# A change to a kernel

A Trainium2 kernel in Tile for eight cores. Each change is traced through the code before it is run; then its result is given, and at the end why.

## The inputs

From the reference program:

~~~python
D_MODEL = 1024
BATCH = 1
SEQ = 1024
DEPTH = 1
N_META = 16
GRID_W = 64
EPS = 1e-6
MLA_HEADS = 8
MLA_NOPE = 128
MLA_ROPE = 64
MLA_V = 128
MLA_Q_RANK = 256
MLA_KV_RANK = 256
MLA_WIDTH = MLA_HEADS * MLA_V
ROPE_BASE = 10000.0
Q_BLOCK = 128
NA_HEADS = 16
NA_HEAD_DIM = 64
NA_WIDTH = NA_HEADS * NA_HEAD_DIM
NA_WIN_R = 8
NA_WIN_C = 16
D_INNER = MLA_WIDTH + NA_WIDTH
IN_SIZES = (MLA_Q_RANK, MLA_KV_RANK, MLA_ROPE, MLA_WIDTH, NA_WIDTH, NA_WIDTH, NA_WIDTH, NA_WIDTH)
D_IN_PROJ = sum(IN_SIZES)
kernel_name = "hybrid_mla_neighbourhood_attention_encoder_layer"
_drawn_inputs = setup_float32
def setup_float32(seed: int = 0) -> dict:
    key = jax.random.key(0)
    ks = jax.random.split(key, 20)
    f32 = jnp.float32
    def nrm(k, shape, scale):
        return jax.random.normal(k, shape, f32) * scale
    def gain(k, shape):
        return 1.0 + 0.05 * jax.random.normal(k, shape, f32)
    return {
        "x": jax.random.normal(ks[0], (BATCH, SEQ, D_MODEL), f32),
        "meta_tokens": nrm(ks[1], (N_META, D_MODEL), 1.0),
        "norm_w": gain(ks[2], (DEPTH, D_MODEL)),
        "w_in": nrm(ks[3], (DEPTH, D_MODEL, D_IN_PROJ), D_MODEL ** -0.5),
        "q_lat_norm_w": gain(ks[4], (DEPTH, MLA_Q_RANK)),
        "kv_lat_norm_w": gain(ks[5], (DEPTH, MLA_KV_RANK)),
        "w_uq": nrm(ks[6], (DEPTH, MLA_Q_RANK, MLA_HEADS * (MLA_NOPE + MLA_ROPE)), MLA_Q_RANK ** -0.5),
        "w_ukv": nrm(ks[7], (DEPTH, MLA_KV_RANK, MLA_HEADS * (MLA_NOPE + MLA_V)), MLA_KV_RANK ** -0.5),
        "mla_qn_w": gain(ks[8], (DEPTH, MLA_NOPE)),
        "mla_qpe_w": gain(ks[9], (DEPTH, MLA_ROPE)),
        "mla_kn_w": gain(ks[10], (DEPTH, MLA_NOPE)),
        "mla_kpe_w": gain(ks[11], (DEPTH, MLA_ROPE)),
        "na_q_norm_w": gain(ks[12], (DEPTH, NA_HEAD_DIM)),
        "na_k_norm_w": gain(ks[13], (DEPTH, NA_HEAD_DIM)),
        "na_rel_bias": nrm(ks[14], (DEPTH, NA_HEADS, 2 * NA_WIN_R - 1, 2 * NA_WIN_C - 1), 0.5),
        "na_meta_bias": nrm(ks[15], (DEPTH, NA_HEADS, N_META), 0.5),
        "w_out": nrm(ks[16], (DEPTH, D_INNER, D_MODEL), D_INNER ** -0.5),
    }
def setup_float32(seed=0):
    import zlib
    import numpy as np
    out = dict(_drawn_inputs(seed))
    spreads = {}
    factors = {'norm_w': 7.907,
     'q_lat_norm_w': 8.0,
     'kv_lat_norm_w': 8.0,
     'mla_qn_w': 8.0,
     'mla_qpe_w': 8.0,
     'mla_kn_w': 8.0,
     'mla_kpe_w': 8.0,
     'na_q_norm_w': 8.0,
     'na_k_norm_w': 8.0,
     'na_meta_bias': 5.907}
    for name, (base, spread) in spreads.items():
        noise = np.random.default_rng([zlib.crc32(name.encode()), seed]).standard_normal(out[name].shape)
        drawn = base * np.exp(spread * noise) if base else spread * noise
        out[name] = jnp.asarray(drawn.astype(out[name].dtype))
    for name, factor in factors.items():
        out[name] = (out[name] * factor).astype(out[name].dtype)
    return out
def setup_inputs():
    return {k: jnp.asarray(v).astype(jnp.bfloat16) for k, v in setup_float32(0).items()}
~~~

## The kernel

This version passes the check below. Parts that the changes do not touch are left out, as marked.

~~~python
import numpy as np
import ml_dtypes
import concourse.bass as bass
from concourse import mybir
from concourse import replica_groups as RG
from contextlib import ExitStack
ALU = mybir.AluOpType
AF = mybir.ActivationFunctionType
AX = mybir.AxisListType
BF = mybir.dt.bfloat16
FH = mybir.dt.float16
F32 = mybir.dt.float32
EPS = 1e-6
ALL = [list(range(8))]
# ... lines 15 to 29 left out
    ident = np.eye(128)
# ... lines 31 to 35 left out
    c0 = np.clip(c - 8, 0, 48)
# ... lines 37 to 47 left out
def kernel(tc, ins, outs):
# ... lines 49 to 60 left out
    with ExitStack() as st:
        cp = st.enter_context(tc.sbuf_pool(name="const", bufs=1))
        wk = st.enter_context(tc.sbuf_pool(name="work", bufs=3))
        sm = st.enter_context(tc.sbuf_pool(name="small", bufs=8))
# ... lines 65 to 69 left out
        def S(shape=(128, 512)):
            return sp_.tile(list(shape), F32, name="s")
        def O(shape):
            return op_.tile(list(shape), F32, name="o")
        def TP(dt):
            return tpp.tile([128, 8, 128], dt, name="tp")
# ... lines 76 to 78 left out
        E = mybir.EngineType
        manual = tc.manual_schedule(engines={E.PE, E.DVE, E.Activation, E.Pool, E.SP})
        manual.__enter__()
        x_own = T([128, 1024], BF, "x_own")
# ... lines 83 to 86 left out
        ident = const[:, 0:128]
        identh = const[:, 128:256].bitcast(FH)
# ... lines 89 to 117 left out
        rope_q = T([128, 8, 128], F32, "rope_q")
# ... lines 119 to 123 left out
        late1.append(sdma(out=rope_q[:], in_=rope_d[16:1040, :].rearrange("(t p) c -> p t c", p=128)))
        wo = T([128, 16, 1024], BF, "wo")
# ... lines 126 to 131 left out
        for i, nm_ in ((6, "na_q_norm_w"), (7, "na_k_norm_w")):
# ... lines 133 to 141 left out
        NP = 4
        PNI = [T([128, 640], BF, f"pni{i}") for i in range(NP)]
        PNE = [T([128, 640], BF, f"pne{i}") for i in range(NP)]
        PM = [T([128, 1152], BF, f"pm{i}") for i in range(2)]
        Vm = T([128, 9, 129], BF, "Vm")
        qpe = T([128, 8, 128], FH, "qpe")
        rrel = T([64, 2, 16], BF, "rrel")
        lw = T([128, 5], F32, "lw")
        kTz = T([128, 2, 1040], FH, "kTz")
        Vna = T([128, 8, 2, 65], BF, "Vna")
        Vx = T([128, 5, 2, 65], BF, "Vx")
        gT = [T([128, 1024], BF, f"gT{i}") for i in range(2)]
        th = T([128, 512], F32, "th")
        qkn = T([128, 9, 256], FH, "qkn")
        jkn = [T([128, 4, 65], F32, f"jkn{i}") for i in range(2)]
        jkm = [T([128, 3, 129], F32, f"jkm{i}") for i in range(2)]
# ... lines 158 to 179 left out
        def rsq(dst, src, n, p=128, eps=True):
            t_ = sm.tile([128, 4], F32, name="ln_t")
            nc.scalar.activation(t_[0:p, 0:n], src, AF.Ln, bias=epsT[0:p, :] if eps else 0.0)
            nc.scalar.activation(dst, t_[0:p, 0:n], AF.Exp, scale=-0.5)
        sndh = T([128, 8, 128], FH, "sndh")
        hT = T([128, 8, 8, 128], FH, "hT")
# ... lines 186 to 217 left out
        every = T([128, 8, 5, 128], FH, "every")
        msn = T([128, 5, 16], FH, "msn")
        with tc.collective(replica_groups=ALL, shared_outs=[hT[:], every[:]], sems=2) as cc:
            inc = cc.remote_dma_broadcast_einops(hT[:], sndh[:], remote_sem=cc.sems[0], repeat="R p a f -> S p R a f")
            cc.wait_inc(cc.sems[0], inc, acquire=[hT[:]])
# ... lines 223 to 233 left out
            def rope_w(dst, tab, w, n, eng=nc.vector):
                p = tab.shape[0]
                eng.tensor_tensor(dst[:, :, 0:64], tab[:, :, 0:64], w.unsqueeze(1).to_broadcast([p, n, 64]), op=ALU.mult)
                eng.tensor_tensor(dst[:, :, 64:96], tab[:, :, 64:96],
                                        w[:, 32:64].unsqueeze(1).to_broadcast([p, n, 32]), op=ALU.mult)
                eng.tensor_tensor(dst[:, :, 96:128], tab[:, :, 96:128],
                                        w[:, 0:32].unsqueeze(1).to_broadcast([p, n, 32]), op=ALU.mult)
            def rope_apply(dst, src, tab, p, n, eng=nc.vector):
                t1 = cp.tile([128, n, 64], F32, name=f"rope1_{n}", tag=f"rope1_{n}")
                t2 = cp.tile([128, n, 64], F32, name=f"rope2_{n}", tag=f"rope2_{n}")
                eng.tensor_tensor(t1[0:p], src, tab[:, :, 0:64], op=ALU.mult)
                eng.tensor_tensor(t2[0:p, :, 0:32], src[:, :, 32:64], tab[:, :, 64:96], op=ALU.mult)
                eng.tensor_tensor(t2[0:p, :, 32:64], src[:, :, 0:32], tab[:, :, 96:128], op=ALU.mult)
                eng.tensor_tensor(dst, t1[0:p], t2[0:p], op=ALU.add)
# ... lines 248 to 250 left out
            def lat_mm(lhs, p, with_q):
                pb = S()
                pk = O([128, 64])
                c0 = 0 if with_q else 256
# ... lines 255 to 258 left out
            def lat_stats(pb, pk, p, with_q):
                ms = T([128, 3], F32, f"lat_ms{p}")
                tot = T([128, 3], F32, f"lat_tot{p}")
                jk = wk.tile([128, 256], F32, name="jk256")
                i0 = 0 if with_q else 1
                for i, (src, n) in enumerate([(pb[0:p, 0:256], 256), (pb[0:p, 256:512], 256), (pk[0:p], 64)]):
                    if i >= i0:
                        sq = nc.scalar.activation(jk[0:p, 0:n], src, AF.Square, scale=n ** -0.5, accum_out=ms[0:p, i:i + 1])
                rsq(tot[0:p, i0:3], ms[0:p, i0:3], 3 - i0, p)
                return tot, sq
            def lat_norm(pb, pk, tot, p, ropetab, with_q):
                ln = T([128, 640], FH, f"lat_n{p}")
                nc.vector.memset(ln[0:p, 576:640], 0.0)
                nc.scalar.activation(ln[0:p, 256:512], pb[0:p, 256:512], AF.Copy, scale=tot[0:p, 1:2])
                kp = T([128, 1, 64], F32, f"kp{p}")
                nc.vector.tensor_scalar(kp[0:p, 0, :], pk[0:p], tot[0:p, 2:3], None, ALU.mult)
                if with_q:
                    nc.vector.tensor_scalar(ln[0:p, 0:256], pb[0:p, 0:256], tot[0:p, 0:1], None, ALU.mult)
                rope_apply(ln[0:p, 512:576].unsqueeze(1), kp[0:p], ropetab, p, 1)
                return ln
            def lat_tr(ln, p, dst, with_q):
                tp = TP(FH)
                b0 = 0 if with_q else 2
                for i in range(b0, 5):
                    nc.tensor.transpose(tp[:, i, 0:p], ln[0:p, i * 128:(i + 1) * 128], identh[0:p, 0:p])
                return nc.vector.tensor_tensor(dst[:, b0:5, :], tp[:, b0:5, 0:p],
                                               lw[:, b0:5].unsqueeze(2).to_broadcast([128, 5 - b0, p]), op=ALU.mult)
            X = T([128, 32, 64], BF, "X")
            def toep_mm(q):
                pb = S([128, 16, 32])
                for kc in range(16):
                    o = 63 - (q * 16 + kc)
                    nc.tensor.matmul(pb[:, kc, :], lhsT=anti[:, o:o + 128], rhs=rrel[:].rearrange("p a b -> p (a b)"), start=True, stop=True)
                return pb
            def toep_ev(q, pb):
                nc.vector.tensor_tensor(X[:, :, q * 16:(q + 1) * 16].rearrange("p a k -> p k a"), pb[:],
                                        mask[:, q * 16:(q + 1) * 16].unsqueeze(2).to_broadcast([128, 16, 32]), op=ALU.add)
            pb, pk = lat_mm(sndh, 128, True)
            late_memsets()
            hm_ = h_norm(xm[:], 16, ssqm)
            tpb = [toep_mm(0), toep_mm(1)]
            tot, sq = lat_stats(pb, pk, 128, True)
            for d in late0:
                after(sq, d)
            toep_ev(0, tpb[0])
            ln = lat_norm(pb, pk, tot, 128, rope_own[:], True)
            toep_ev(1, tpb[1])
            h_transpose(hm_, 16, hm)
            ev = lat_tr(ln, 128, snd, True)
            for d in late1:
                after(ev, d)
            inc = cc.remote_dma_broadcast_einops(every[:], snd[:], remote_sem=cc.sems[1], repeat="R p a f -> S p R a f")
            cc.wait_inc(cc.sems[1], inc, acquire=[every[:]])
        tpb = [toep_mm(2), toep_mm(3)]
        toep_ev(2, tpb[0])
        toep_ev(3, tpb[1])
        pb, pk = lat_mm(hm, 16, False)
        tot, sq = lat_stats(pb, pk, 16, False)
        ln = lat_norm(pb, pk, tot, 16, rmw[:], False)
        lat_tr(ln, 16, msn, False)
        Xf = X[:].rearrange("p (h i) k -> p h (i k)", h=2)
        XI = T([128, 2, 592], BF, "XI")
        for hh in range(2):
            nc.gpsimd.tensor_copy(XI[:, hh, 0:576], Xf[:, hh, 3 * 64:12 * 64])
            nc.gpsimd.tensor_copy(XI[:, hh, 576:592], mb[:, hh, :])
            nc.gpsimd.memset(XI[0:64, hh, 512:576], -30000.0)
            nc.gpsimd.memset(XI[64:128, hh, 0:64], -30000.0)
        qT = T([128, 1024], FH, "qT")
        qnT = T([128, 1024], FH, "qnT")
        qpT = T([128, 1024], FH, "qpT")
        knT = T([128, 1040], FH, "knT")
        mq = T([128, 9, 2, 128], FH, "mq")
        qpr = T([128, 8, 64], F32, "qpr")
        yT = [sndh[:].bitcast(BF), h_[:].bitcast(BF).rearrange("p (a b) -> p a b", b=128)]
        yr = [T([128, 8, 128], BF, f"yr{i}") for i in range(2)]
        smx = T([128, 8, 16], F32, "smx")
# ... lines 335 to 371 stand in the diff
            def cp(self):
# ... lines 373 to 388 stand in the diff
                                        self.pb[0:p, 0:256].rearrange("p (a b) -> p a b", b=64),
                                        self.r[0:p].unsqueeze(2).to_broadcast([p, 4, 64]), op=ALU.mult)
# ... lines 391 to 408 stand in the diff
                    return
# ... lines 410 to 428 stand in the diff
                self.pb = pb = S([128, 448])
                if t < 8:
                    for b in range(2):
                        nc.tensor.matmul(pb[:, 0:192], lhsT=src[:, b, :], rhs=wuq[:, b, :], start=b == 0, stop=b == 1)
                for b in range(2):
                    mm = nc.tensor.matmul(pb[0:p, 192:448], lhsT=src[:, 2 + b, 0:p], rhs=wukv[:, b, :], start=b == 0, stop=b == 1)
                if t == 0:
                    for d in late2:
                        after(mm, d)
# ... lines 438 to 444 stand in the diff
                else:
                    nc.scalar.activation(jk[0:p, 1, 0:128], pb[0:p, 192:320], AF.Square)
            def red(self):
                p, jk = self.p, self.jk
                self.ms = ms = sm.tile([128, 4], F32, name="ms4")
                if self.t < 8:
                    nc.vector.tensor_reduce(ms[:, 0:3], jk[:], AX.X, ALU.add)
                else:
# ... lines 453 to 681 stand in the diff
~~~

## The check

Each version is built for the chip and then run in the instruction-level simulator with its race detector on. The run must end, and the outputs must be finite and agree with the reference within bounds. A version can fail by a data race, a semaphore race, a deadlock, NaN or inf, wrong values, a read of memory that it has not written, or a refusal by the build. The simulator fills memory that was never written with NaN and refuses most reads of bytes that still belong to an earlier tile. Tile gives a tile its slot at its first write; tiles of one tag take their slots in the order in which the code first writes them, while other ready work may be reordered; a deadlock over slots is found when the kernel is built.

## Change 1, to the kernel above

~~~diff
--- before.py
+++ after.py
@@ -335,37 +335,101 @@
         nmx = T([128, 8], F32, "nmx")
         vmeta = T([16, 2, 64], BF, "vmeta")
         EDGE = {0: 7, 1: 5, 6: 3, 7: 1}
-        cnt = {"i": 0, "e": 0, "m": 0}
+        cnt = {"i": 0, "e": 0, "m": 0, "jkn": 0, "jkm": 0}
         flat = lambda ap: ap.rearrange("p a b -> p (a b)")
+        OPS = {}
+        CAP = dict(s=4, tp=2, op=2, sb=3, ptn=3, ptm=3, y=3, pi=4, pe=4, pm=2, jkn=2, jkm=2, th=1)
+        class Op:
+            def __init__(self, name, eng, dur, fn, deps, alloc, use):
+                self.name, self.eng, self.dur, self.fn = name, eng, dur, fn
+                self.deps = [d if isinstance(d, tuple) else (d, None) for d in deps]
+                self.alloc, self.use = alloc, use
+                OPS[name] = self
         class Unit:
-            def a(self): pass
-            def b0(self): pass
-            def b1(self): pass
-            def c(self): pass
-            def dp(self): pass
-            def dn(self): pass
-            def sq(self): pass
-            def red(self): pass
-            def cp(self): pass
-            def le(self): pass
-            def dq(self): pass
-            def ta(self): pass
-            def tc_(self): pass
-            def dv(self): pass
-            def e(self): pass
-            def f(self): pass
+            def op(self, key, eng, dur, deps=(), alloc=(), use=(), fn=None):
+                nm = self.nm_
+                own = lambda h: nm + "/" + h
+                deps = [(d if isinstance(d, tuple) else d if "." in d else nm + "." + d) for d in deps]
+                Op(nm + "." + key, eng, dur, fn or getattr(self, key), deps,
+                   [(a.split(":")[0], own(a.split(":")[1])) for a in alloc],
+                   [own(u) for u in use] + [own(a.split(":")[1]) for a in alloc])
+        def schedule(ops, start):
+            prio = {o.name: i for i, o in enumerate(ops)}
+            uses = {}
+            for o in ops:
+                for h in o.use:
+                    uses[h] = uses.get(h, 0) + 1
+            freed, log = {}, {p: [] for p in CAP}
+            fin, begin = {}, {}
+            queues = {e: [o for o in ops if o.eng == e] for e in "PAVG"}
+            free = {e: start for e in "PAVG"}
+            now, left = start, len(ops)
+            while left:
+                nxt = []
+                for e in "PAVG":
+                    if free[e] > now + 1e-9:
+                        nxt.append(free[e])
+                        continue
+                    for o in queues[e]:
+                        t = 0.0
+                        for d, lat in o.deps:
+                            if d not in fin:
+                                t = None
+                                break
+                            if lat is None:
+                                lat = 0.03 if OPS[d].eng == e == "P" else 0.15
+                            t = max(t, fin[d] + lat)
+                        if t is None:
+                            continue
+                        for p, h in o.alloc:
+                            k = len(log[p]) - CAP[p]
+                            if k >= 0:
+                                if uses[log[p][k]]:
+                                    t = None
+                                    break
+                                t = max(t, freed[log[p][k]] + 0.15)
+                        if t is None:
+                            continue
+                        if t > now + 1e-9:
+                            nxt.append(t)
+                            continue
+                        begin[o.name], fin[o.name] = now, now + o.dur
+                        free[e] = now + o.dur
+                        nxt.append(free[e])
+                        for p, h in o.alloc:
+                            log[p].append(h)
+                        for h in o.use:
+                            uses[h] -= 1
+                            freed[h] = max(freed.get(h, 0), fin[o.name])
+                        queues[e].remove(o)
+                        left -= 1
+                        break
+                assert nxt, [(e, [o.name for o in queues[e]][:4]) for e in "PAVG"]
+                now = min(nxt)
+            return sorted(ops, key=lambda o: (begin[o.name], prio[o.name])), begin, fin
         class InQKV(Unit):
             def __init__(self, t):
                 self.t, self.p = t, (128 if t < 8 else 16)
+                self.nm_ = f"I{t}"
+                self.op("a", "P", 1.62, alloc=["s:pb"])
+                self.op("sq", "A", 0.264, ["a"], ["jkn:jk"], ["pb"])
+                self.op("cp", "A", 0.158, ["a"], use=["pb"])
+                self.op("red", "V", 0.34, ["sq"], use=["jk"])
+                self.op("ln", "A", 0.1, ["red"])
+                self.op("ex", "A", 0.1, ["ln"])
+                self.op("dn", "V", 0.335, ["ex"], use=["pb"])
+                if t >= 4:
+                    self.op("vx", "G", 0.92 if t == 8 else 0.23, ["cp"])
             def a(self):
                 self.pb = S()
                 for k in range(8):
                     l = hT[:, self.t, k, :] if self.t < 8 else hm[:, k, :]
                     nc.tensor.matmul(self.pb[0:self.p, 0:384], lhsT=l, rhs=wn[:, k, 0:384], start=k == 0, stop=k == 7)
             def sq(self):
-                t, p, pb = self.t, self.p, self.pb
-                jk = self.jk = jkn[t % 2]
-                nc.scalar.activation(jk[0:p, :, 0:64], pb[0:p, 0:256].rearrange("p (a b) -> p a b", b=64), AF.Square)
+                p = self.p
+                self.jk = jkn[cnt["jkn"] % 2]
+                cnt["jkn"] += 1
+                nc.scalar.activation(self.jk[0:p, :, 0:64], self.pb[0:p, 0:256].rearrange("p (a b) -> p a b", b=64), AF.Square)
             def red(self):
                 self.ms = sm.tile([128, 4], F32, name="ms4")
                 nc.vector.tensor_reduce(self.ms[0:self.p], self.jk[0:self.p], AX.X, ALU.add)
@@ -373,16 +437,22 @@
                 t = self.t
                 v = self.pb[0:self.p, 256:384].rearrange("p (h d) -> p h d", h=2)
                 nc.scalar.copy(Vna[:, t, :, 0:64] if t < 8 else vmeta[:], v)
+            def vx(self):
+                t = self.t
                 if t == 8:
                     for i in range(4):
                         nc.gpsimd.tensor_copy(Vx[64:80, i, :, 0:64], vmeta[:])
                     nc.gpsimd.tensor_copy(Vx[0:16, 4, :, 0:64], vmeta[:])
-                elif t >= 4:
+                else:
                     nc.gpsimd.tensor_copy(Vx[0:64, t - 4, :, :], Vna[0:64, t, :, :])
-            def le(self):
+            def ln(self):
+                p = self.p
+                self.lt = sm.tile([128, 4], F32, name="ln_t")
+                nc.scalar.activation(self.lt[0:p], self.ms[0:p], AF.Ln)
+            def ex(self):
                 p = self.p
                 self.r = sm.tile([128, 4], F32, name="r4")
-                rsq(self.r[0:p], self.ms[0:p], 4, p, eps=False)
+                nc.scalar.activation(self.r[0:p], self.lt[0:p], AF.Exp, scale=-0.5)
             def dn(self):
                 t, p = self.t, self.p
                 nc.vector.tensor_tensor(qkn[0:p, t, :].rearrange("p (a b) -> p a b", b=64),
@@ -391,18 +461,28 @@
         class InG(Unit):
             def __init__(self, half, q):
                 self.half, self.q = half, q
+                self.nm_ = f"G{half}{q}"
+                self.op("a", "P", 2.15, GDEP, ["s:pg"])
+                self.op("th_", "A", 0.5 + (1.3 if half == 0 and q == 0 else 0), ["a"] + LNS, ["th:th"], ["pg"])
+                self.op("g", "V", 0.6, ["th_"], use=["pg", "th"])
             def a(self):
                 self.pg = S()
                 c0 = 512 - self.half * 128
                 for k in range(8):
                     nc.tensor.matmul(self.pg[:], lhsT=wn[:, k, c0:c0 + 128], rhs=hT[:, self.q * 4:self.q * 4 + 4, k, :], start=k == 0, stop=k == 7)
-            def c(self):
+            def th_(self):
                 nc.scalar.activation(th[:], self.pg[:], AF.Tanh, scale=0.5)
+            def g(self):
                 nc.vector.scalar_tensor_tensor(gT[self.half][:, self.q * 512:self.q * 512 + 512], th[:], 1.0, self.pg[:], ALU.add, ALU.mult)
         class QKT(Unit):
             def __init__(self, t, n):
                 self.t, self.n = t, n
-            def ta(self):
+                self.nm_ = f"Q{t}"
+                self.op("a", "P", 0.075 * n * (1 if t == 8 else 2), [f"I{t + i}.dn" for i in range(n)], ["tp:tp"])
+                if t < 8:
+                    self.op("q", "A", 0.145 + 0.107 * n, ["a"], use=["tp"])
+                self.op("k", "V", 0.13 + 0.134 * n, ["a"], use=["tp"])
+            def a(self):
                 self.tp = TP(FH)
                 if self.t == 8:
                     nc.tensor.transpose(self.tp[:, 0, 0:16], qkn[0:16, 8, 128:256], identh[0:16, 0:16])
@@ -410,19 +490,31 @@
                 for j in range(2):
                     for i in range(self.n):
                         nc.tensor.transpose(self.tp[:, j * 4 + i, :], qkn[:, self.t + i, j * 128:j * 128 + 128], identh)
-            def tc_(self):
+            def q(self):
+                n = self.n
+                nc.scalar.activation(qT[:, self.t * 128:(self.t + n) * 128], flat(self.tp[:, 0:n, :]), AF.Copy, scale=wq2[:, 1:2])
+            def k(self):
                 tp, n = self.tp, self.n
                 if self.t == 8:
                     nc.vector.tensor_copy(kTz[0:64, 0, 1024:1040], tp[0:64, 0, 0:16])
                     nc.vector.tensor_copy(kTz[64:128, 1, 1024:1040], tp[64:128, 0, 0:16])
                     return
                 sl = slice(self.t * 128, (self.t + n) * 128)
-                nc.scalar.activation(qT[:, sl], flat(tp[:, 0:n, :]), AF.Copy, scale=wq2[:, 1:2])
                 nc.vector.tensor_copy(kTz[0:64, 0, sl], flat(tp[0:64, 4:4 + n, :]))
                 nc.vector.tensor_copy(kTz[64:128, 1, sl], flat(tp[64:128, 4:4 + n, :]))
         class Up(Unit):
             def __init__(self, t):
                 self.t, self.p = t, (128 if t < 8 else 16)
+                self.nm_ = f"U{t}"
+                self.op("a", "P", 0.46, ["AT27.x"] if t < 8 else (), alloc=["s:pb"])
+                self.op("sq", "A", 0.37, ["a"], ["jkm:jk"], ["pb"])
+                self.op("cp", "A", 0.158, ["a"], use=["pb"])
+                self.op("red", "V", 0.472, ["sq"], use=["jk"])
+                self.op("ln", "A", 0.1, ["red"])
+                self.op("ex", "A", 0.1, ["ln"])
+                self.op("dn", "V", 0.335, ["ex"], use=["pb"])
+                if t < 8:
+                    self.op("qp", "A", 0.198, ["ex"], use=["pb"])
             def a(self):
                 t, p = self.t, self.p
                 src = every[:, t] if t < 8 else msn
@@ -438,7 +530,8 @@
                 self.qk = pb[:, 0:384].rearrange("p (a b) -> p a b", b=192)[:, :, 0:128]
             def sq(self):
                 p, pb = self.p, self.pb
-                jk = self.jk = jkm[self.t % 2]
+                jk = self.jk = jkm[cnt["jkm"] % 2]
+                cnt["jkm"] += 1
                 if self.t < 8:
                     nc.scalar.activation(jk[:, 0:2, 0:128], self.qk, AF.Square)
                     nc.scalar.activation(jk[:, 2, 0:64], pb[:, 128:192], AF.Square)
@@ -453,229 +546,324 @@
                     nc.vector.tensor_reduce(ms[0:p, 1:2], jk[0:p, 1, :], AX.X, ALU.add)
             def cp(self):
                 nc.scalar.copy(Vm[0:self.p, self.t, 0:128], self.pb[0:self.p, 320:448])
-            def le(self):
-                p = self.p
+            def ln(self):
+                p, sl = self.p, slice(0, 3) if self.t < 8 else slice(1, 2)
+                self.lt = sm.tile([128, 4], F32, name="ln_t")
+                nc.scalar.activation(self.lt[0:p, sl], self.ms[0:p, sl], AF.Ln)
+            def ex(self):
+                p, sl = self.p, slice(0, 3) if self.t < 8 else slice(1, 2)
                 self.r = sm.tile([128, 4], F32, name="r4")
-                sl = slice(0, 3) if self.t < 8 else slice(1, 2)
-                rsq(self.r[0:p, sl], self.ms[0:p, sl], sl.stop - sl.start, p, eps=False)
+                nc.scalar.activation(self.r[0:p, sl], self.lt[0:p, sl], AF.Exp, scale=-0.5)
             def dn(self):
                 t, p, r = self.t, self.p, self.r
                 if t < 8:
                     nc.vector.tensor_tensor(mq[:, t], self.qk, r[:, 0:2].unsqueeze(2).to_broadcast([128, 2, 128]), op=ALU.mult)
-                    nc.scalar.activation(qpr[:, t, :], self.pb[:, 128:192], AF.Copy, scale=r[:, 2:3])
                 else:
                     nc.vector.tensor_scalar(mq[0:p, t, 1, :], self.pb[0:p, 192:320], r[0:p, 1:2], None, ALU.mult)
+            def qp(self):
+                nc.scalar.activation(qpr[:, self.t, :], self.pb[:, 128:192], AF.Copy, scale=self.r[:, 2:3])
         class UpT(Unit):
             def __init__(self, g):
                 self.g = g
-            def ta(self):
+                self.nm_ = f"T{g}"
+                if g == 2:
+                    self.op("a", "P", 0.08, ["U8.dn"], ["tp:tp"])
+                    self.op("k", "V", 0.08, ["a"], use=["tp"])
+                    return
+                us = [4 * g + i for i in range(4)]
+                self.op("ro", "G", 2.3, ["RW.x"] + [f"U{u}.qp" for u in us])
+                self.op("a", "P", 0.6, [f"U{u}.dn" for u in us], ["tp:tp"])
+                self.op("q", "A", 0.571, ["a"], use=["tp"])
+                self.op("k", "V", 0.331, ["a"], use=["tp"])
+                self.op("b", "P", 0.3, ["ro"], ["tp:tq"])
+                self.op("kb", "V", 0.331, ["b"], use=["tq"])
+            def ro(self):
+                g = self.g
+                rope_apply(qpe[:, g * 4:g * 4 + 4, 0:64], qpr[:, g * 4:g * 4 + 4, :], rope_q[:, g * 4:g * 4 + 4, :], 128, 4, nc.gpsimd)
+            def a(self):
                 g = self.g
                 self.tp = tp = TP(FH)
                 if g == 2:
                     nc.tensor.transpose(tp[:, 0, 0:16], mq[0:16, 8, 1, :], identh[0:16, 0:16])
                     return
-                for i in range(4):
-                    nc.tensor.transpose(tp[:, i, :], mq[:, g * 4 + i, 0, :], identh)
-                for i in range(4):
-                    nc.tensor.transpose(tp[:, 4 + i, :], mq[:, g * 4 + i, 1, :], identh)
-            def tc_(self):
+                for j in range(2):
+                    for i in range(4):
+                        nc.tensor.transpose(tp[:, j * 4 + i, :], mq[:, g * 4 + i, j, :], identh)
+            def q(self):
+                sl = slice(self.g * 512, self.g * 512 + 512)
+                nc.scalar.activation(qnT[:, sl], flat(self.tp[:, 0:4, :]), AF.Copy, scale=wq2[:, 0:1])
+            def k(self):
                 g, tp = self.g, self.tp
                 if g == 2:
                     nc.vector.tensor_copy(knT[:, 1024:1040], tp[:, 0, 0:16])
                     return
-                sl = slice(g * 512, g * 512 + 512)
-                nc.scalar.activation(qnT[:, sl], flat(tp[:, 0:4, :]), AF.Copy, scale=wq2[:, 0:1])
-                nc.vector.tensor_copy(knT[:, sl], flat(tp[:, 4:8, :]))
-                rope_apply(qpe[:, g * 4:g * 4 + 4, 0:64], qpr[:, g * 4:g * 4 + 4, :], rope_q[:, g * 4:g * 4 + 4, :], 128, 4, nc.gpsimd)
-            def dq(self):
-                g = self.g
-                if g == 2:
-                    return
-                tp = TP(FH)
+                nc.vector.tensor_copy(knT[:, g * 512:g * 512 + 512], flat(tp[:, 4:8, :]))
+            def b(self):
+                self.tq = TP(FH)
                 for i in range(4):
-                    nc.tensor.transpose(tp[:, i, :], qpe[:, g * 4 + i, :], identh)
-                nc.vector.tensor_copy(qpT[:, g * 512:g * 512 + 512], flat(tp[:, 0:4, :]))
-        class RopeW(Unit):
-            def c(self):
-                rope_w(rope_q[:], rope_q[:], pewf[:, 0, :], 8, nc.gpsimd)
+                    nc.tensor.transpose(self.tq[:, i, :], qpe[:, self.g * 4 + i, :], identh)
+            def kb(self):
+                nc.vector.tensor_copy(qpT[:, self.g * 512:self.g * 512 + 512], flat(self.tq[:, 0:4, :]))
+        class Misc(Unit):
+            def __init__(self, nm, eng, dur, fn, deps=()):
+                self.nm_ = nm
+                self.op("x", eng, dur, deps, fn=fn)
         class NA(Unit):
+            half = 0
             def __init__(self, t):
                 self.t = t
                 self.edge = t in EDGE
-                self.t0 = min(max(t - 2, 0), 4)
-            def a(self):
-                t, t0 = self.t, self.t0
-                lhs = qT[:, t * 128:(t + 1) * 128]
+                self.t0 = t0 = min(max(t - 2, 0), 4)
+                self.n = 528 if self.edge else 592
+                self.nm_ = f"N{t}"
+                hi = t0 + 4 + (0 if self.edge else 1)
+                need = sorted({"Q8.k"} | {f"Q{q}.{c}" for q, n in QT for c in "qk" if q < hi and q + n > t0})
+                need += LAST
+                LAST[:] = [f"N{t}.a1"]
+                self.op("ar", "P", 0.12, need, ["op:rem"])
+                self.op("a0", "P", 0.28, need, ["s:s0"])
+                self.op("a1", "P", 0.28, need, ["s:s1"])
+                self.op("b0", "V", 0.2 if self.edge else 0.32, ["ar"], ["sb:b0", "sb:b1"], ["rem"])
+                self.op("b1", "V", 0.61, ["a0", (f"N{t}.b0", 0.0)], use=["s0", "b0"])
+                self.op("b2", "V", 0.61, ["a1", (f"N{t}.b0", 0.0)], use=["s1", "b1"])
+                self.op("mn", "V", 0.071, ["b0", "b1", "b2"])
+                pk = "pe" if self.edge else "pi"
+                for hh in range(2):
+                    self.op(f"c{hh}", "A", 0.63 if self.edge else 0.68, ["mn"], [f"{pk}:p{hh}"], [f"b{hh}"], fn=lambda hh=hh: self.c(hh))
+                    self.op(f"dp{hh}", "P", 0.36, [f"c{hh}"], [f"tp:t{hh}", f"ptn:pt{hh}"], [f"p{hh}"], fn=lambda hh=hh: self.dp(hh))
+                self.op("pc0", "A", 0.584, ["dp0"], use=["t0", "pt0"])
+                self.op("pc1", "V", 0.398, ["dp1"], use=["t1", "pt1"])
+                v = [f"I{t0 + i}.cp" for i in range(4)] + ["I8.vx"] + ([] if self.edge else [f"I{t0 + 4}.vx"])
+                self.op("e", "P", 0.42, ["pc0", "pc1"] + v, ["op:o2"], ["pt0", "pt1"])
+                self.op("ri_", "V", 0.077, ["e"], use=["o2"])
+                self.op("y0", "A", 0.4, ["ri_"], ["y:y"], ["o2"])
+                self.op("f", "P", 0.08, ["y0"], ["tp:tf"], ["y"])
+                self.op("fe", "V", 0.2, ["f", f"G0{t // 4}.g"], use=["tf"])
+            def ar(self):
+                lhs = qT[:, self.t * 128:(self.t + 1) * 128]
+                t0 = self.t0
                 self.rem = O([128, 2, 80])
                 for hh in range(2):
                     if not self.edge:
                         nc.tensor.matmul(self.rem[:, hh, 0:64], lhsT=lhs, rhs=kTz[:, hh, t0 * 128 + 512:t0 * 128 + 576], start=True, stop=True)
                     nc.tensor.matmul(self.rem[:, hh, 64:80], lhsT=lhs, rhs=kTz[:, hh, 1024:1040], start=True, stop=True)
-                self.sa = []
-                for hh in range(2):
-                    sa = S()
-                    nc.tensor.matmul(sa[:], lhsT=lhs, rhs=kTz[:, hh, t0 * 128:t0 * 128 + 512], start=True, stop=True)
-                    self.sa.append(sa)
+                self.sa = [None, None]
+            def am(self, hh):
+                self.sa[hh] = S()
+                nc.tensor.matmul(self.sa[hh][:], lhsT=qT[:, self.t * 128:(self.t + 1) * 128],
+                                 rhs=kTz[:, hh, self.t0 * 128:self.t0 * 128 + 512], start=True, stop=True)
+            def a0(self):
+                self.am(0)
+            def a1(self):
+                self.am(1)
             def bias(self, hh):
-                e = self.edge
-                b1 = Xf[:, hh, EDGE[self.t] * 64:EDGE[self.t] * 64 + 512] if e else XI[:, hh, 0:512]
+                b1 = Xf[:, hh, EDGE[self.t] * 64:EDGE[self.t] * 64 + 512] if self.edge else XI[:, hh, 0:512]
                 nc.vector.tensor_tensor_reduce(self.sb[hh][:, 0:512], self.sa[hh][:], b1, -1.0, 3.0e38, ALU.add, ALU.min, self.nm[:, hh, 0:1])
             def b0(self):
-                e = self.edge
-                self.n = n = 528 if e else 592
+                e, n = self.edge, self.n
                 self.sb = [wk.tile([128, 592], F32, name="sbias") for _ in range(2)]
                 self.nm = nm = sm.tile([128, 2, 3], F32, name="nmn")
                 for hh in range(2):
                     b2 = mb[:, hh, :] if e else XI[:, hh, 512:592]
                     s2 = self.rem[:, hh, 64:80] if e else self.rem[:, hh, :]
                     nc.vector.tensor_tensor_reduce(self.sb[hh][:, 512:n], s2, b2, -1.0, 3.0e38, ALU.add, ALU.min, nm[:, hh, 1:2])
+                self.P, self.tp, self.PT = [None, None], [None, None], [None, None]
+            def b1(self):
                 self.bias(0)
-            def b1(self):
+            def b2(self):
                 self.bias(1)
+            def mn(self):
                 nc.vector.tensor_tensor(self.nm[:, :, 2:3], self.nm[:, :, 0:1], self.nm[:, :, 1:2], op=ALU.min)
-            def c(self):
-                self.P = []
-                for hh in range(2):
-                    k = "e" if self.edge else "i"
-                    P = (PNE if self.edge else PNI)[cnt[k] % NP]
-                    cnt[k] += 1
-                    nc.scalar.activation(P[:, 0:self.n], self.sb[hh][:, 0:self.n], AF.Exp, bias=self.nm[:, hh, 2:3], scale=-1.0)
-                    self.P.append(P)
-            def dp(self):
-                self.tp = []
-                self.PT = [wk.tile([128, 5, 128], BF, name="ptn") for _ in range(2)]
-                for hh in range(2):
-                    tp = TP(BF)
-                    for j in range(5):
-                        nc.tensor.transpose(tp[:, j, :], self.P[hh][:, j * 128:(j + 1) * 128], ident)
-                    self.tp.append(tp)
+            def c(self, hh):
+                k = "e" if self.edge else "i"
+                P = self.P[hh] = (PNE if self.edge else PNI)[cnt[k] % NP]
+                cnt[k] += 1
+                nc.scalar.activation(P[:, 0:self.n], self.sb[hh][:, 0:self.n], AF.Exp, bias=self.nm[:, hh, 2:3], scale=-1.0)
+            def dp(self, hh):
+                self.PT[hh] = wk.tile([128, 5, 128], BF, name="ptn")
+                tp = self.tp[hh] = TP(BF)
+                for j in range(5):
+                    nc.tensor.transpose(tp[:, j, :], self.P[hh][:, j * 128:(j + 1) * 128], ident)
+            def pc0(self):
                 nc.scalar.copy(self.PT[0][:], self.tp[0][:, 0:5, :])
-            def dv(self):
+            def pc1(self):
                 nc.vector.tensor_copy(self.PT[1][:], self.tp[1][:, 0:5, :])
             def e(self):
-                t = self.t
-                o2 = O([128, 2, 65])
+                o2 = self.o2 = O([128, 2, 65])
                 for hh in range(2):
                     for j in range(5):
-                        rhs = Vna[:, self.t0 + j, hh, :] if j < 4 else Vx[:, 4 if self.edge else t - 2, hh, :]
+                        rhs = Vna[:, self.t0 + j, hh, :] if j < 4 else Vx[:, 4 if self.edge else self.t - 2, hh, :]
                         nc.tensor.matmul(o2[:, hh, :], lhsT=self.PT[hh][:, j, :], rhs=rhs, start=j == 0, stop=j == 4)
-                ri = sm.tile([128, 2], F32, name="ri")
-                nc.vector.reciprocal(ri[:], flat(o2[:, :, 64:65]))
+            def ri_(self):
+                self.ri = sm.tile([128, 2], F32, name="ri")
+                nc.vector.reciprocal(self.ri[:], flat(self.o2[:, :, 64:65]))
+            def y0(self):
                 self.y = wk.tile([128, 128], BF, name="yn")
                 for hh in range(2):
-                    nc.scalar.activation(self.y[:, hh * 64:hh * 64 + 64], o2[:, hh, 0:64], AF.Copy, scale=ri[:, hh:hh + 1])
-            half = 0
+                    nc.scalar.activation(self.y[:, hh * 64:hh * 64 + 64], self.o2[:, hh, 0:64], AF.Copy, scale=self.ri[:, hh:hh + 1])
             def f(self):
-                tp = TP(BF)
-                nc.tensor.transpose(tp[:, 0, :], self.y[:], ident)
-                nc.vector.tensor_tensor(yT[self.half][:, self.t, :], tp[:, 0, :], gT[self.half][:, self.t * 128:self.t * 128 + 128], op=ALU.mult)
+                self.tf = TP(BF)
+                nc.tensor.transpose(self.tf[:, 0, :], self.y[:], ident)
+            def fe(self):
+                nc.vector.tensor_tensor(yT[self.half][:, self.t, :], self.tf[:, 0, :], gT[self.half][:, self.t * 128:self.t * 128 + 128], op=ALU.mult)
         class MetaS(Unit):
-            def ta(self):
+            def __init__(self):
+                self.nm_ = "MS"
+                self.op("a", "P", 0.8, ["T0.q", "T1.q", "T2.k", "T0.kb", "T1.kb"], ["op:ob"])
+                self.op("c", "A", 0.158, ["a"], use=["ob"])
+                self.op("r", "V", 0.202, ["c"])
+            def a(self):
                 self.ob = ob = O([128, 8, 16])
                 for t in range(8):
                     ql = slice(t * 128, (t + 1) * 128)
                     nc.tensor.matmul(ob[:, t, :], lhsT=qnT[:, ql], rhs=knT[:, 1024:1040], start=True, stop=False)
                     nc.tensor.matmul(ob[:, t, :], lhsT=qpT[:, ql], rhs=msn[:, 4, :], start=False, stop=True)
-            def tc_(self):
+            def c(self):
                 nc.scalar.copy(smx[:], self.ob[:])
+            def r(self):
                 nc.vector.tensor_reduce(nmx[:], smx[:], AX.X, ALU.max, negate=True)
         class MLA(Unit):
             half = 1
             def __init__(self, t):
                 self.t = t
-            def a(self):
+                self.nm_ = f"M{t}"
+                prev = list(LAST)
+                LAST[:] = [f"M{t}.a1"]
+                for c in range(2):
+                    self.op(f"a{c}", "P", 0.54, [f"T{t // 4}.q", f"T{t // 4}.kb", f"T{c}.k"] + prev, [f"s:s{c}"], fn=lambda c=c: self.a(c))
+                self.op("b0", "V", 0.6, ["a0"], use=["s0"])
+                self.op("b1", "V", 0.6, ["a1"], use=["s1"])
+                self.op("b2", "V", 0.13, ["b0", "b1", "MS.r"])
+                self.op("c0", "A", 0.571, ["b2"], ["pm:p"], ["s0"], fn=lambda: self.c(0))
+                self.op("c1", "A", 0.771, ["b2", "c0"], use=["s1", "p"], fn=lambda: self.c(1))
+                self.op("dp0", "P", 0.29, ["c0"], ["tp:t0", "ptm:pt"], ["p"], fn=lambda: self.dp(0))
+                self.op("dp1", "P", 0.36, ["c1", "dp0"], ["tp:t1"], ["p", "pt"], fn=lambda: self.dp(1))
+                self.op("pc0", "A", 0.478, ["dp0"], use=["t0", "pt"])
+                self.op("pc1", "V", 0.398, ["dp1"], use=["t1", "pt"])
+                self.op("e", "P", 0.62, ["pc0", "pc1"], ["op:o2"], ["pt"])
+                self.op("ri_", "V", 0.077, ["e"], use=["o2"])
+                self.op("y0", "A", 0.25, ["ri_"], ["y:y"], ["o2"])
+                self.op("f", "P", 0.08, ["y0"], ["tp:tf"], ["y"])
+                self.op("fe", "V", 0.2, ["f", f"G1{t // 4}.g"], use=["tf"])
+            def a(self, c):
+                if c == 0:
+                    self.sc = [None, None]
+                    self.tp = [None, None]
                 ql = slice(self.t * 128, (self.t + 1) * 128)
-                self.sc = sc = [S(), S()]
-                for c in range(2):
-                    nc.tensor.matmul(sc[c][:], lhsT=qnT[:, ql], rhs=knT[:, c * 512:(c + 1) * 512], start=True, stop=False)
-                    nc.tensor.matmul(sc[c][:], lhsT=qpT[:, ql], rhs=every[:, c * 4:(c + 1) * 4, 4, :], start=False, stop=True)
+                sc = self.sc[c] = S()
+                nc.tensor.matmul(sc[:], lhsT=qnT[:, ql], rhs=knT[:, c * 512:(c + 1) * 512], start=True, stop=False)
+                nc.tensor.matmul(sc[:], lhsT=qpT[:, ql], rhs=every[:, c * 4:(c + 1) * 4, 4, :], start=False, stop=True)
             def b0(self):
                 self.nm = sm.tile([128, 3], F32, name="nmm")
                 nc.vector.tensor_reduce(self.nm[:, 0:1], self.sc[0][:], AX.X, ALU.max, negate=True)
             def b1(self):
+                nc.vector.tensor_reduce(self.nm[:, 1:2], self.sc[1][:], AX.X, ALU.max, negate=True)
+            def b2(self):
                 nm = self.nm
-                nc.vector.tensor_reduce(nm[:, 1:2], self.sc[1][:], AX.X, ALU.max, negate=True)
                 nc.vector.scalar_tensor_tensor(nm[:, 2:3], nm[:, 0:1], nm[:, 1:2], nmx[:, self.t:self.t + 1], ALU.min, ALU.min)
-            def c(self):
-                self.P = P = PM[cnt["m"] % 2]
-                cnt["m"] += 1
-                for c in range(2):
-                    nc.scalar.activation(P[:, c * 512:(c + 1) * 512], self.sc[c][:], AF.Exp, bias=self.nm[:, 2:3])
-                nc.scalar.activation(P[:, 1024:1040], smx[:, self.t, :], AF.Exp, bias=self.nm[:, 2:3])
-            def dp(self):
-                self.PT = wk.tile([128, 9, 128], BF, name="ptm")
-                self.tp = []
-                for h in range(2):
-                    tp = TP(BF)
-                    for j in range(4 + h):
-                        nc.tensor.transpose(tp[:, j, :], self.P[:, (h * 4 + j) * 128:(h * 4 + j + 1) * 128], ident)
-                    self.tp.append(tp)
+            def c(self, c):
+                if c == 0:
+                    self.P = PM[cnt["m"] % 2]
+                    cnt["m"] += 1
+                P = self.P
+                nc.scalar.activation(P[:, c * 512:(c + 1) * 512], self.sc[c][:], AF.Exp, bias=self.nm[:, 2:3])
+                if c == 1:
+                    nc.scalar.activation(P[:, 1024:1040], smx[:, self.t, :], AF.Exp, bias=self.nm[:, 2:3])
+            def dp(self, h):
+                if h == 0:
+                    self.PT = wk.tile([128, 9, 128], BF, name="ptm")
+                tp = self.tp[h] = TP(BF)
+                for j in range(4 + h):
+                    nc.tensor.transpose(tp[:, j, :], self.P[:, (h * 4 + j) * 128:(h * 4 + j + 1) * 128], ident)
+            def pc0(self):
                 nc.scalar.copy(self.PT[:, 0:4, :], self.tp[0][:, 0:4, :])
-            def dv(self):
+            def pc1(self):
                 nc.vector.tensor_copy(self.PT[:, 4:9, :], self.tp[1][:, 0:5, :])
             def e(self):
-                o2 = O([128, 129])
+                o2 = self.o2 = O([128, 129])
                 for j in range(9):
                     nc.tensor.matmul(o2[:], lhsT=self.PT[:, j, :], rhs=Vm[:, j, :], start=j == 0, stop=j == 8)
-                ri = sm.tile([128, 2], F32, name="ri")
-                nc.vector.reciprocal(ri[:, 0:1], o2[:, 128:129])
+            def ri_(self):
+                self.ri = sm.tile([128, 2], F32, name="ri")
+                nc.vector.reciprocal(self.ri[:, 0:1], self.o2[:, 128:129])
+            def y0(self):
                 self.y = wk.tile([128, 128], BF, name="yn")
-                nc.scalar.activation(self.y[:], o2[:, 0:128], AF.Copy, scale=ri[:, 0:1])
-            f = NA.f
-        I, G, U, N, M = InQKV, InG, Up, NA, MLA
-        steps = [[I(8)], [I(0)], [I(1)], [I(2), U(8)], [I(3), U(0)], [I(4), U(1), QKT(8, 1)], [I(5), U(2), QKT(0, 4)],
-                 [N(0), U(3)], [I(6), U(4), QKT(4, 2), RopeW()], [N(1), U(5)], [I(7), U(6), UpT(2)], [N(2), U(7), G(0, 0), UpT(0)],
-                 [N(3), QKT(6, 2)], [N(4), UpT(1), G(0, 1)], [N(5), G(1, 0)], [N(6), G(1, 1)]]
-        n1 = len(steps)
-        steps += [[MetaS(), M(0)], [N(7)]] + [[M(i)] for i in range(1, 8)]
-        order = [("dq", 2), ("t", 0), ("a", 0), ("sq", 0), ("red", 0), ("cp", 0), ("le", 0), ("dn", 0),
-                 ("b0", 0), ("dp", 2), ("b1", 0), ("dv", 2), ("c", 0), ("e", 3), ("f", 4)]
-        def run_step(i):
-            for st_, lag in order:
-                if 0 <= i - lag < len(steps):
-                    for u in steps[i - lag]:
-                        if st_ == "t":
-                            u.ta()
-                            u.tc_()
-                            continue
-                        getattr(u, st_)()
-                        if st_ == "f" and isinstance(u, NA) and u.t == 7:
-                            exchange(0)
-                        if st_ == "f" and isinstance(u, MLA) and u.t == 7:
-                            exchange(1)
+                nc.scalar.activation(self.y[:], self.o2[:, 0:128], AF.Copy, scale=self.ri[:, 0:1])
+            f, fe = NA.f, NA.fe
+        class OutP(Unit):
+            def __init__(self, q):
+                self.q = q
+                self.nm_ = f"O{q}"
+                self.op("a", "P", 1.05, [("X0.x", 3.0)], [f"s:p{q}"])
+            def a(self):
+                q = self.q
+                pbs[q] = S([128, 256])
+                for R in range(8):
+                    nc.tensor.matmul(pbs[q][:], lhsT=yr[0][:, R, :], rhs=wo[:, 8 + R, q * 256:(q + 1) * 256], start=R == 0, stop=False)
         def exchange(i):
+            cc = ccs[0]
             inc = cc.remote_dma_broadcast_einops(yr[i][:], yT[i], remote_sem=cc.sems[i], rearrange="R p S f -> S p R f")
             cc.wait_inc(cc.sems[i], inc, acquire=[yr[i][:]])
-        for i in range(n1):
-            run_step(i)
+        fin = hT[:].rearrange("p r k f -> p r (k f)").bitcast(BF)
+        def enter():
+            ccs.append(st2.enter_context(tc.collective(replica_groups=ALL, shared_outs=[fin, yr[0][:], yr[1][:]], sems=6)))
+        I, U, N, M = InQKV, Up, NA, MLA
+        QT = [(0, 4), (4, 2), (6, 2)]
+        LNS = [f"{a}.ex" for a in [f"I{i}" for i in range(9)] + [f"U{i}" for i in range(9)]]
+        GDEP = ["U7.red"]
+        LAST = []
+        build = {
+            "AT27": lambda: Misc("AT27", "G", 0.01, lambda: None, []),
+            "RW": lambda: Misc("RW", "G", 2.6, lambda: rope_w(rope_q[:], rope_q[:], pewf[:, 0, :], 8, nc.gpsimd), [("AT27.x", 2.0)]),
+            "EN": lambda: Misc("EN", "G", 0.5, enter, [f"G{h}{q}.a" for h in range(2) for q in range(2)] + ["T0.ro", "T1.ro"]),
+            "X0": lambda: Misc("X0", "G", 1.0, lambda: exchange(0), ["EN.x"] + [f"N{t}.fe" for t in range(8)]),
+            "X1": lambda: Misc("X1", "G", 1.0, lambda: exchange(1), ["X0.x"] + [f"M{t}.fe" for t in range(8)]),
+            "MS": MetaS,
+        }
+        for t in range(9):
+            build[f"I{t}"] = lambda t=t: InQKV(t)
+            build[f"U{t}"] = lambda t=t: Up(t)
+        for t in range(8):
+            build[f"N{t}"] = lambda t=t: NA(t)
+            build[f"M{t}"] = lambda t=t: MLA(t)
+        for t, n in QT + [(8, 1)]:
+            build[f"Q{t}"] = lambda t=t, n=n: QKT(t, n)
+        for g in range(3):
+            build[f"T{g}"] = lambda g=g: UpT(g)
+        for h in range(2):
+            for q in range(2):
+                build[f"G{h}{q}"] = lambda h=h, q=q: InG(h, q)
+        for q in range(4):
+            build[f"O{q}"] = lambda q=q: OutP(q)
+        ORDER = ("AT27 RW I8 I0 I1 I2 U8 I3 U0 I4 U1 Q8 T2 Q0 I5 U2 N0 U3 I6 U4 Q4 T0 N1 U5 I7 U6 N2 U7 G00 Q6 N3 T1 "
+                 "N4 G01 N5 G10 N6 G11 EN MS M0 N7 X0 M1 M2 M3 M4 M5 M6 M7 O0 O1 O2 O3 X1").split()
+        for nm_ in ORDER:
+            build[nm_]()
+        seq, _, _ = schedule(list(OPS.values()), 22.0)
+        st2 = st.enter_context(ExitStack())
+        ccs, pbs = [], [None] * 4
+        for o in seq:
+            o.fn()
         res = [T([128, 256], BF, f"res{c}") for c in range(4)]
-        fin = hT[:].rearrange("p r k f -> p r (k f)").bitcast(BF)
         finq = [fin[:, :, q * 256:(q + 1) * 256] for q in range(4)]
         o_v = out[0].rearrange("(a p) b -> p a b", p=128)
-        with tc.collective(replica_groups=ALL, shared_outs=[fin, yr[0][:], yr[1][:]], sems=6) as cc:
-            pbs = []
-            for i in range(n1, len(steps) + 4):
-                run_step(i)
-                q = i - len(steps)
-                if q >= 0:
-                    pbs.append(S([128, 256]))
-                    for R in range(8):
-                        nc.tensor.matmul(pbs[q][:], lhsT=yr[0][:, R, :], rhs=wo[:, 8 + R, q * 256:(q + 1) * 256], start=R == 0, stop=False)
+        cc = ccs[0]
+        for q in range(4):
+            for R in range(8):
+                nc.tensor.matmul(pbs[q][:], lhsT=yr[1][:, R, :], rhs=wo[:, R, q * 256:(q + 1) * 256], start=False, stop=R == 7)
+            nc.vector.tensor_tensor(res[q][:], pbs[q][:], x_own[:, q * 256:(q + 1) * 256], op=ALU.add)
+        manual.__exit__(None, None, None)
+        for arm in tc.SwitchCoreId(engines=[mybir.EngineType.Pool], n=128):
+            me = arm.logical % 8
+            base = arm.logical - me
+            dst = RG.logical_to_physical_core_id(base, 0)
+            ad = RG.CoreAddress.from_physical(dst)
+            masks = [RG.get_dma_mask_from_physical(RG.logical_to_physical_core_id(base + q, 0), dst) for q in range(8)]
             for q in range(4):
-                for R in range(8):
-                    nc.tensor.matmul(pbs[q][:], lhsT=yr[1][:, R, :], rhs=wo[:, R, q * 256:(q + 1) * 256], start=False, stop=R == 7)
-                nc.vector.tensor_tensor(res[q][:], pbs[q][:], x_own[:, q * 256:(q + 1) * 256], op=ALU.add)
-            manual.__exit__(None, None, None)
-            for arm in tc.SwitchCoreId(engines=[mybir.EngineType.Pool], n=128):
-                me = arm.logical % 8
-                base = arm.logical - me
-                dst = RG.logical_to_physical_core_id(base, 0)
-                ad = RG.CoreAddress.from_physical(dst)
-                masks = [RG.get_dma_mask_from_physical(RG.logical_to_physical_core_id(base + q, 0), dst) for q in range(8)]
+                cc.remote_dma(finq[q][:, me, :], res[q][:], remote_sem=cc.sems[2 + q], pid=ad.pnc, routing_id=ad.rid, dma_engine_mask=masks[me])
+            if me == 0:
                 for q in range(4):
-                    cc.remote_dma(finq[q][:, me, :], res[q][:], remote_sem=cc.sems[2 + q], pid=ad.pnc, routing_id=ad.rid, dma_engine_mask=masks[me])
-                if me == 0:
-                    for q in range(4):
-                        cc.wait_inc(cc.sems[2 + q], sum(bin(m).count("1") for m in masks), acquire=[finq[q]])
+                    cc.wait_inc(cc.sems[2 + q], sum(bin(m).count("1") for m in masks), acquire=[finq[q]])
+        st2.close()
         for q in range(4):
             sdma(out=o_v[:, :, q * 256:(q + 1) * 256], in_=finq[q])
~~~

### Trace

1. The hunks in order.
 - `OPS`, `CAP`, `Op`, `Unit.op` and `schedule` replace the step table. A greedy list scheduler for queues P, A, V and G fixes the issue order.
 - `InQKV`, `InG`, `QKT`, `Up` and `UpT` are split into single-engine pieces. They touch tags `s`, `tp`, `ms4`, `ln_t`, `r4` and buffers `jkn`, `jkm`, `th`, `qpe`.
 - `NA`, `MetaS` and `MLA` are split likewise. They touch `o`, `sbias`, `ptn`, `ptm`, `yn`, `PNI`, `PNE`, `PM`.
 - `OutP` takes four `s` tiles as `pbs`. `exchange` uses `ccs[0]`, and the collective is entered by op `EN`.
 - The tail closes the collective through `st2.close()`.

2. Are the operands legal? G gets only `tensor_copy` and rope operations on SBUF tiles (`vmeta`, `Vx`, `qpr`, `qpe`), so GpSimd never meets PSUM, which the Trainium skill's PSUM page forbids it. The A pieces are `activation` and `copy`; the V pieces read at most one PSUM tensor each. This closes.

3. Is each moved read emitted after its write? `seq` is sorted by `begin`, and an op begins only after every dep is in `fin`. `Vx` is written by `vx`; `e` names `I8.vx` and, for interior tiles, `I{t0+4}.vx`. `vmeta` is written by `I8.cp` and read by `vx`, which depends on `cp`. `qpr` is written by `qp`; `ro` lists all four `U.qp` and `RW.x`. `b` depends on `ro`, and MLA's score matmuls on `T.q`, `T.kb`, `T.k`. `M.e` does not name `U*.cp`, but `U*.cp` stands far ahead on the Activation queue by priority. Nothing unwritten shows.

4. Does `EN` expose `hT` too early? Its deps hold all four `G.a`, and `G.a` waits on `U7.red`. The `I*.a` matmuls stand before `U7` in `ORDER`. Likely closed, though `EN` does not name them.

5. Do the rotating tiles match `CAP`? `jkn=2`, `jkm=2`, `pi=pe=4`, `pm=2`, `th=1` match the explicit lists. `wk` has `bufs=3`, which matches `ptn=3`, `ptm=3`, `y=3` and `sb=3`. The `sm` tags have 8 slots and are unmodelled, but in-flight units are bounded by four `s` slots. The pool lines for `s`, `tp` and `o` are left out.

6. Does the slot test count an op with two allocations? The lines are `for p, h in o.alloc: k = len(log[p]) - CAP[p]`, and `log[p].append(h)` runs only after both tests. `N.b0` allocates `["sb:b0", "sb:b1"]`, so both tests use the same `k`.
 - N0.b0: len 0, k = -3; two tiles taken, indices 0 and 1.
 - N1.b0: len 2, k = -1 for both; it passes without any free. It takes indices 2 and 3, yet three slots exist. Index 3 really needs index 0, which is N0's first `sbias`.
 - N4.b0: len 8, k = 5, which is N2's second tile. The second allocation, index 9, really needs index 6, N3's first tile.
 So the model lets N(t+1).b0 start while N(t)'s first tile is live.

7. Can that only stall, or does it lock? N(t)'s first `sbias` is last read by `c0` on Activation, which needs `mn` on Vector. If N(t+1).b0 stands before N(t).mn in the Vector queue, its second write waits for `c0`, `c0` waits for `mn`, and `mn` stands behind that write. The PSUM page calls the VectorE queue strict FIFO, and `manual_schedule` covers DVE, so the order holds. That is a cycle.

8. Does the model produce that order? `mn` depends on `b2` with latency None, and only P gets 0.03, so V gets 0.15. After `b2` ends, `mn` is not ready for 0.15 and the loop takes the next ready V op. N(t+1).ar needs only N(t).a1 plus 0.03 and takes 0.12, so N(t+1).b0 is ready at about a1 + 0.30. N(t).b1 and b2 each take 0.61 on V, so b0 of the next tile is usually ready when `b2` ends.

9. A hand run of the first pair. From 22.0, P runs I8, I0, I1, I2, U8, I3, U0, I4, U1, Q8, T2, I5, Q0, U2, U3, I6, then N0.ar to about 38.14 and N0.a1 to about 39.00. N1.ar follows at about 39.03 to 39.15, so N1.b0 is ready at about 39.30. On V, `b1` and `b2` run one after the other, to about 39.87. `mn` is ready at about 40.02. U3.dn becomes ready near 38.94 and outranks N1.b0, so it fills the gap and `mn` comes first. So this pair escapes.

10. Later pairs. For N2 to N7 the same gap opens after every `b2`. The block on N(t+1).b0 is N(t-1).c1, normally finished by then. Only a higher-priority V op ready at that moment (an earlier unit's `dn`, `pc1` or `fe`) keeps it out. As projection units run out, fewer such ops remain. One miss among these pairs is enough.

11. `OutP`: `uses` counts only its own op, so the model frees the `s` slot after 1.05, while `pbs[q]` is read by the final `tensor_tensor` after `X1`. If an O op fills a P gap before M7.a1, a later score tile is planned into a bank held until after M7. M(t+1).a0 waits 0.03 after M(t).a1, which leaves such a gap if a slot is free. With X0 plus 3.0 falling mid-M, this is a second possible slot cycle.

12. Can `N.a0` run before `N.ar`? `self.sa` is set in `ar`, and `a0` does not depend on it. If the `op` slot is late while an `s` slot is free, the Python line would break. This is possible but needs a particular alignment.

13. Weighing. Data ordering looks complete, and Tile inserts the waits. The weak points are the slot counts of steps 6 and 11, which both end in a queue waiting on its own later entry, found at build. They are not certain without the full simulated order, but the chances are repeated. The forecast is a deadlock. If it passes, the riskiest access is the second `sbias` write in `b0`, closed only by `mn` happening to come first on V.

Verdict before the run: it deadlocks (chance of passing: 36 in 100).

### Result

The version deadlocked.

~~~text
concourse.bass_interp.DeadlockException: Deadlock detected!
Tile o_1156 (needed by I-1157, InstMatmult from kernel.py::649) is waiting for a slot of tag 'o' (without tag= or offset=, a tile's tag is its name) of pool 'op' (bufs=2); all of that tag's slots are held by o_1121, o_1130.
Tile sbias_1147 (needed by I-1150, InstCustomDveAnt from kernel.py::669) is waiting for a slot of tag 'sbias' (without tag= or offset=, a tile's tag is its name) of pool 'work' (bufs=3); all of that tag's slots are held by sbias_1095, sbias_1096, sbias_1146.
If the tiles on a line above must be live at the same time, raise bufs= for their tag or give some of them another tag.
Core 0, ins I-1154, InstReciprocal from kernel.py::699 deadlocked waiting for instruction I-1150, InstCustomDveAnt from kernel.py::669 to start in instruction I-1154
Core 0, ins I-1155, InstTensorCopy from kernel.py::606 deadlocked waiting for instruction I-1154, InstReciprocal from kernel.py::699 to start in instruction I-1155
Core 0, ins I-1158, InstMatmult from kernel.py::649 deadlocked waiting for instruction I-1157, InstMatmult from kernel.py::649 to start in instruction I-1158
Core 0, ins I-1160, InstActivation from kernel.py::703 deadlocked waiting for instruction I-1154, InstReciprocal from kernel.py::699 to complete in instruction I-1160
Core 0, ins I-1161, InstActivation from kernel.py::703 deadlocked waiting for instruction I-1154, InstReciprocal from kernel.py::699 to complete in instruction I-1161
Core 0, ins I-1161, InstActivation from kernel.py::703 deadlocked waiting for instruction I-1160, InstActivation from kernel.py::703 to start in instruction I-1161
Core 0, ins I-1163, InstMatmult from kernel.py::653 deadlocked waiting for instruction I-1158, InstMatmult from kernel.py::649 to start in instruction I-1163
Core 0, ins I-1164, InstTensorTensor from kernel.py::676 deadlocked waiting for instruction I-1155, InstTensorCopy from kernel.py::606 to start in instruction I-1164
[cut]
~~~

## Trying a fix

Steps 6 to 8 found it. `I-1150`, the next tile's `b0`, needs `sbias_1147` while `sbias_1095`, `sbias_1096`, `sbias_1146` fill `bufs=3`; `mn`, `I-1164` at line 676, queues behind it through `I-1155` and `I-1154`. The repair counts same-tag allocations. Steps 11 and 12 name neighbouring slips, mended too.

~~~diff
--- before.py
+++ after.py
@@ -382,6 +382,6 @@
                         if t is None:
                             continue
-                        for p, h in o.alloc:
-                            k = len(log[p]) - CAP[p]
+                        for j, (p, h) in enumerate(o.alloc):
+                            k = len(log[p]) + sum(a[0] == p for a in o.alloc[:j]) - CAP[p]
                             if k >= 0:
                                 if uses[log[p][k]]:
@@ -614,4 +614,5 @@
                 self.t = t
                 self.edge = t in EDGE
+                self.sa = [None, None]
                 self.t0 = t0 = min(max(t - 2, 0), 4)
                 self.n = 528 if self.edge else 592
@@ -648,5 +649,4 @@
                         nc.tensor.matmul(self.rem[:, hh, 0:64], lhsT=lhs, rhs=kTz[:, hh, t0 * 128 + 512:t0 * 128 + 576], start=True, stop=True)
                     nc.tensor.matmul(self.rem[:, hh, 64:80], lhsT=lhs, rhs=kTz[:, hh, 1024:1040], start=True, stop=True)
-                self.sa = [None, None]
             def am(self, hh):
                 self.sa[hh] = S()
@@ -795,5 +795,5 @@
                 self.q = q
                 self.nm_ = f"O{q}"
-                self.op("a", "P", 1.05, [("X0.x", 3.0)], [f"s:p{q}"])
+                self.op("a", "P", 1.05, [("X0.x", 3.0), "M7.a1"], [f"s:p{q}"])
             def a(self):
                 q = self.q
~~~

The second `sbias` of a tile now waits in the model for the previous tile's `c0`, hence for `mn`, so `b0` cannot precede `mn` on Vector. `OutP` takes its held banks after the last score tile, and `a0` no longer needs `ar` to have run. No space is added. The order of all later operations shifts, which could expose an unnamed dependency, a greedy dead end in `schedule`, or a wrong `CAP` for the left-out PSUM pools. Chance of passing: 80 in 100.

The patched version passed the check.

The run confirms that the patched version builds and agrees with the reference; it was not run on a chip. The new `k` cures the fault: the model now plans both `sbias` tiles against three slots. That gives up starting the next `b0` before the earlier `c0` has ended. The three edits ran together. The message ties only the new `k` to the fault; the `OutP` dependency and the moved `self.sa` were not tested alone, so neither is proven necessary; the former keeps `OutP` out of gaps before `M7.a1`.

## Why change 1 failed

The rule comes from the code: `bufs=3` and an order fixed by `manual_schedule` mean that an issue order is safe only if each write's slot can be freed by operations that do not stand behind that write. A test that uses one `k` for two tiles of a tag does not establish this for the second. The old step table used the same three slots, protected by its hand order: each step's `c` preceded the next step's `b0`.

On a chip. The build stops while the instructions are being ordered, so no program exists and nothing reaches a chip.

The trace in hindsight. Step 6 decided it: one `k` for two allocations against three slots. Steps 7 and 8 gave the fixed-queue cycle.

Step 5's counts are true: `sb=3` matches `bufs=3` in number, but step 6 shows that the test does not enforce it. Its bound on the `sm` tags is too narrow: an `NA` unit's `nmn` and `ri` are read after the last use of its `s` tiles.

Step 2's list for G is incomplete: `EN`, `X0` and `X1` also go there. They touch no PSUM tile, so its conclusion stands.

Step 8 says that N(t+1).ar needs only N(t).a1, which is false: `need` also names Q pieces, the previous score tile may be M0's (for N7), and `ar` allocates an `op` slot. For the same reason step 10's "Only a higher-priority V op" is too strong, since a late `ar` also keeps the next `b0` out.

Step 10 names the slot block of the model rightly: both tests of N(t+1).b0 use k = 2(t+1) - 3 = 2t - 1, which is N(t-1)'s second tile, freed by its `c1`. The slot that the second tile truly needs is index 2t, N(t)'s first.

Step 9's times are a hand estimate; slot pools in step 5 rest on left-out lines. The printed message shows neither step 11's doubt nor step 12's hazard. The patched version closes both as a precaution, and its run does not show whether either would have occurred.

To carry over. When a hand-written scheduler models rotating tile slots, run its slot test for an op that takes two tiles of one tag, and check that the second is counted one later than the first.
